# A change to a kernel

A Trainium2 kernel in Tile. Each change is traced through the code before it is run; then its result is given, and at the end why.

## The inputs

From the reference program:

~~~python
D_MODEL = 2048
BATCH = 1
SEQ = 512
DEPTH = 1
MIX_WIDTH = D_MODEL
ATTN_WIDTH = MIX_WIDTH // 2
LRU_WIDTH = MIX_WIDTH - ATTN_WIDTH
HEAD_DIM = 64
N_Q_HEADS = ATTN_WIDTH // HEAD_DIM
N_KV_HEADS = 4
Q_PER_KV = N_Q_HEADS // N_KV_HEADS
WINDOW = 128
BLOCK = 128
ROPE_THETA = 10000.0
LRU_BLOCK = 64
N_LRU_BLOCKS = LRU_WIDTH // LRU_BLOCK
CONV_WIDTH = 4
CONV_PAD_LEFT = 2
CONV_PAD_RIGHT = CONV_WIDTH - 1 - CONV_PAD_LEFT
LRU_C = 8.0
PEER_HEADS = 8
PEER_QDIM = 256
PEER_HALF = PEER_QDIM // 2
N_KEYS = 128
N_EXPERTS = N_KEYS * N_KEYS
PEER_TOPK = 16
PEER_CHUNK = 128
EPS = 1e-6
NEG = -1e30
Q_COLS = N_Q_HEADS * HEAD_DIM
KV_COLS = N_KV_HEADS * HEAD_DIM
IN_COLS = Q_COLS + 2 * KV_COLS + 2 * LRU_WIDTH
kernel_name = "hymba_swa_rglru_peer_encoder"
~~~

The reference program's inputs, by name, type and shape:

~~~text
x: float32 [1, 512, 2048]
g_mix: float32 [1, 2048]
w_in: float32 [1, 2048, 3584]
sink: float32 [1, 16]
conv_w: float32 [1, 4, 1024]
conv_b: float32 [1, 1024]
fwd_wa: float32 [1, 16, 64, 64]
fwd_ba: float32 [1, 1024]
fwd_wx: float32 [1, 16, 64, 64]
fwd_bx: float32 [1, 1024]
fwd_lam: float32 [1, 1024]
bwd_wa: float32 [1, 16, 64, 64]
bwd_ba: float32 [1, 1024]
bwd_wx: float32 [1, 16, 64, 64]
bwd_bx: float32 [1, 1024]
bwd_lam: float32 [1, 1024]
g_attn_out: float32 [1, 1024]
g_lru_out: float32 [1, 1024]
w_out: float32 [1, 2048, 2048]
g_ffn: float32 [1, 2048]
w_pq: float32 [1, 2048, 2048]
sub_k1: float32 [1, 8, 128, 128]
sub_k2: float32 [1, 8, 128, 128]
u_emb: float32 [1, 16384, 2048]
v_emb: float32 [1, 16384, 2048]
g_final: float32 [2048]
~~~

## The kernel

This version passes the check below. Parts that the changes do not touch are left out, as marked.

~~~python
from contextlib import ExitStack
import numpy as np
import concourse.bass as bass
import concourse.tile as tile
from concourse import mybir
from concourse._compat import with_exitstack
F32 = mybir.dt.float32
F32R = mybir.dt.float32r
I32 = mybir.dt.int32
U32 = mybir.dt.uint32
AF = mybir.ActivationFunctionType
ALU = mybir.AluOpType
AX = mybir.AxisListType
PSUM = bass.MemoryType.PSUM
DRAM = bass.MemoryType.DRAM
S = 512
D = 2048
KD = D // 128
NT = S // 128
# ... lines 20 to 24 left out
NH = 8
TOPK = 16
NSLOT = NH * TOPK
# ... lines 28 to 32 left out
NBA = 32
NBB = 16
NB1 = NBA + NBB
TD = DW - NB1
TB = 28
NTB = TD // TB
PR = 8
NP = NBLK // PR
LEAD = 1
# ... lines 42 to 47 stand in the diff
C_CB = 48
C_BA = 56
C_BX = 72
C_LAM = 88
C_GA = 104
C_GB = 112
NCOL = 120
def stage_plan():
# ... lines 56 to 62 stand in the diff
    for n in range(len(G_STEPS)):
        if n == 2:
            tasks += [("lists", 2)]
# ... lines 66 to 80 stand in the diff
            t = tasks.pop(0)
            if t[0] == "g":
                cost, arg = ((1.37, 2.2, 1.22), (2.06, 0.6, 1.22))[t[1] % 2], t[1]
            elif t[0] == "pre":
# ... lines 85 to 100 stand in the diff
        hooks.append(cur)
    nbg = -(-len(hooks) // 4)
    hooks += [[] for _ in range(4 * nbg - len(hooks))]
    lead0 = nbg + N_TRANS
    done, runs, order = lead0, [], [("u", b) for b in range(lead0)]
    order += [("w", b) for b in range(PR + LEAD)]
    for g in range(NP - 1):
        b0 = (g + 1) * PR
        r = NBLK - done if g == NP - 2 else min(max(3, b0 + PR + LEAD - done), NBLK - done)
        todo, run = list(range(b0 + LEAD, b0 + PR)), []
        if g:
            order.append(("w", b0))
        for i in range(r):
# ... lines 114 to 116 left out
            run.append(now)
            order += [("w", b) for b in now] + [("u", done + i)]
        assert not todo or todo == [NBLK - 1]
        order += [("w", b) for b in todo]
        done += r
        runs.append(run)
    seen, spilled = [], set()
    for kind, b in order:
        if kind == "u":
            seen.append(b)
        elif b < seen[-1] - 1:
            spilled.add(b)
    return hooks, lead0, runs, spilled
@with_exitstack
def tile_encoder(
    ctx: ExitStack,
    tc: tile.TileContext,
    x: bass.AP,
    xt: bass.AP,
    cols: bass.AP,
    w1: bass.AP,
    w2: bass.AP,
    gw: bass.AP,
    sink: bass.AP,
    w_out: bass.AP,
    w_pq: bass.AP,
    sk: bass.AP,
    u_t: bass.AP,
    u_emb: bass.AP,
    v_emb: bass.AP,
    v_t: bass.AP,
    g_ffn: bass.AP,
    g_final: bass.AP,
    ident: bass.AP,
    iota: bass.AP,
    rope: bass.AP,
    mask: bass.AP,
    out: bass.AP,
):
    nc = tc.nc
    V, A, P, T = nc.vector, nc.scalar, nc.gpsimd, nc.tensor
    def pool(name, bufs=1, side="left", **kw):
        es = ExitStack()
        p = es.enter_context(tc.tile_pool(name=name, bufs=bufs, side=side, reuse_waits="tile", **kw))
# ... lines 161 to 163 left out
    hooks, lead0, runs, spilled = stage_plan()
    const, _ = pool("const")
    rawp, _ = pool("raw", bufs=3)
    hip, _ = pool("hi", bufs=2)
    lop, _ = pool("lo", bufs=2)
    stat, _ = pool("stat", bufs=2)
    psA = ctx.enter_context(tc.tile_pool(name="psA", bufs=4, space=PSUM))
    psB = ctx.enter_context(tc.tile_pool(name="psB", bufs=2, space=PSUM))
    psC = ctx.enter_context(tc.tile_pool(name="psC", bufs=2, space=PSUM))
    dram = ctx.enter_context(tc.tile_pool(name="dram", bufs=1, space=DRAM))
# ... lines 174 to 180 stand in the diff
    eps_sb = const.tile([128, 1], F32, name="eps_sb")
    cols_sb = const.tile([128, NCOL], F32, name="cols_sb")
    def col(c):
        return cols_sb[:, c:c + 1]
    srcs = []
    w1_order = [0, 2]
    for ct in range(2, 8):
        w1_order += [2 * ct - 3, 2 * ct]
    w1_order += [13, 15]
    for i in w1_order:
        srcs.append((w1[i], "p k c -> p (k c)"))
    for c in (2, 0, 1):
        for kq in range(4):
            srcs.append((w2[c, kq], "p k c -> p (k c)"))
    for half in (1, 0):
        for c in range(4):
            for kq in range(2):
                srcs.append((w_out[c, 2 * half + kq], "p k c -> p (k c)"))
    for c in range(4):
        for kq in range(4):
            srcs.append((w_pq[c, kq], "p k c -> p (k c)"))
# ... lines 202 to 217 left out
    st = {"next": 0, "split": 0, "xp": None, "defer": False}
# ... lines 219 to 221 left out
    def load(i):
# ... lines 223 to 225 left out
        raw = rawp.tile([128, D], F32, tag="raw", name="raw")
# ... lines 227 to 231 left out
    def split(i):
        load(i)
        raw = raws.pop(i)
        if i < N3 and i % 3 == 2:
            hi = st["xp"].tile([128, D], F32R, tag="hi", name="hi")
            lo = st["xp"].tile([128, D], F32R, tag="lo", name="lo")
        else:
            hi = hip.tile([128, D], F32R, tag="hi", name="hi")
            lo = lop.tile([128, D], F32R, tag="lo", name="lo")
        A.copy(hi, raw)
        pend_lo.append((P if i in on_pool else None if i in on_both else V, lo, raw, hi))
# ... lines 243 to 247 left out
    def flush_lo():
        while pend_lo:
            e, lo, raw, hi = pend_lo.pop(0)
            for en, c in ((e, slice(0, D)),) if e else ((V, slice(0, D // 2)), (P, slice(D // 2, D))):
                en.tensor_tensor(lo[:, c], raw[:, c], hi.bitcast(F32)[:, c], op=ALU.subtract)
            if st["defer"]:
                load(st["split"] + 2)
    def ahead(n):
        while st["split"] < min(st["next"] + n, len(srcs)):
            split(st["split"])
            st["split"] += 1
    def take(n=2):
        ahead(min(n, N3 - st["next"]) if st["next"] + 2 < N3 else min(n, 2))
        i = st["next"]
        st["next"] += 1
        return parts.pop(i)
# ... lines 264 to 267 left out
    def rstd_of(ssq, n, w=1):
        r = stat.tile([128, w], F32, tag=f"rstd{w}", name="rstd")
        A.activation(out=r, in_=ssq, func=AF.Sqrt, scale=1.0 / n, bias=eps_sb)
        V.reciprocal(out=r, in_=r)
# ... lines 272 to 276 left out
    xsp, xs_close = pool("xs", bufs=4, side="right")
# ... lines 278 to 281 left out
    rstd = const.tile([128, NT], F32, name="rstd")
    rstd8 = const.tile([128, NT], F32, name="rstd8")
    rstdb = const.tile([128, NT], F32, name="rstdb")
    rstda = const.tile([128, NT], F32, name="rstda")
    sums = const.tile([128, 2, NB1], F32, name="sums")
# ... lines 287 to 297 left out
    P.dma_start(out=id_sb, in_=ident)
# ... lines 299 to 307 left out
    P.memset(ones, 1.0)
    V.tensor_scalar(out=nl, in0=lam, scalar1=-1.0, scalar2=None, op0=ALU.mult)
    V.tensor_tensor(sg, lam, nl, op=ALU.min)
    A.activation(out=sg, in_=sg, func=AF.Sigmoid)
    V.tensor_scalar(out=hb, in0=cols_sb[:, C_BA:C_BA + 32], scalar1=0.5, scalar2=None, op0=ALU.mult)
    V.tensor_scalar(out=t1, in0=sg, scalar1=-1.0, scalar2=2.0, op0=ALU.mult, op1=ALU.add)
    V.reciprocal(out=t1, in_=t1)
    V.tensor_tensor(t1, t1, sg, op=ALU.mult)
    V.tensor_tensor(t2, t1, t1, op=ALU.mult)
    V.tensor_scalar(out=sp2, in0=t2, scalar1=1.0 / 17, scalar2=None, op0=ALU.mult)
    for n in (15, 13, 11, 9, 7, 5, 3):
        V.scalar_tensor_tensor(out=sp2, in0=sp2, scalar=1.0 / n, in1=t2, op0=ALU.add, op1=ALU.mult)
    V.scalar_tensor_tensor(out=sp2, in0=sp2, scalar=1.0, in1=t1, op0=ALU.add, op1=ALU.mult)
    V.tensor_scalar(out=nl, in0=nl, scalar1=0.0, scalar2=None, op0=ALU.max)
    V.scalar_tensor_tensor(out=sp2, in0=sp2, scalar=2.0, in1=nl, op0=ALU.mult, op1=ALU.add)
    V.tensor_scalar(out=sp2, in0=sp2, scalar1=2.0, scalar2=None, op0=ALU.mult)
    V.tensor_scalar(out=sp4, in0=sp2, scalar1=-2.0, scalar2=None, op0=ALU.mult)
# ... lines 325 to 339 left out
    for tt in range(NT):
        raw = xsp.tile([128, D], F32, tag="xs", name="xs")
        nc.sync.dma_start(out=raw, in_=x[tt * 128:(tt + 1) * 128, :])
        A.activation(out=raw, in_=raw, func=AF.Square, accum_out=ssq[:, tt:tt + 1])
# ... lines 344 to 347 left out
    V.tensor_scalar(out=rstd8, in0=r4, scalar1=HD ** -0.5, scalar2=None, op0=ALU.mult)
    xs_close()
    V.memset(sums, 0.0)
    V.tensor_reduce(out=sums[:, 0, 0:NBA], in_=id_sb.rearrange("p (q t) -> p t q", q=4), op=ALU.add, axis=AX.X)
    V.tensor_reduce(out=sums[:, 1, NBA:NB1], in_=id_sb.rearrange("p (q t) -> p t q", q=8), op=ALU.add, axis=AX.X)
    V.tensor_reduce(out=pick8, in_=id_sb.rearrange("p (q t) -> p q t", q=8), op=ALU.add, axis=AX.X)
# ... lines 354 to 364 left out
        P.dma_start(out=t[0:64, :, 0:64], in_=gw[ct, 0:64])
        P.dma_start(out=t[64:128, :, 64:128], in_=gw[ct, 64:128])
# ... lines 367 to 369 left out
    for tt in range(NT):
        rb = lru2.tile([128, 128], F32, tag="rb", name="rb", bufs=NT)
        V.tensor_scalar(out=rb, in0=id_sb, scalar1=0.0, scalar2=rstd[:, tt:tt + 1], op0=ALU.mult, op1=ALU.add)
# ... lines 373 to 384 left out
        V.tensor_scalar(out=cv, in0=xrp[:, 0:S], scalar1=col(C_CW + ct), scalar2=col(C_CB + ct),
                        op0=ALU.mult, op1=ALU.add)
# ... lines 387 to 393 left out
            p = psA.tile([128, S], F32, tag="A", name=f"ps_gate{g}")
# ... lines 395 to 444 left out
        V.tensor_tensor(h, q[0][0], q[1][0], op=ALU.add)
        hs[ct] = h
    def lru_gelu(ct):
        A.activation(out=gls[ct], in_=gls[ct], func=AF.Gelu_apprx_tanh)
    def lru_out(ct):
        y, gl = hs.pop(ct), gls.pop(ct)
        V.tensor_tensor(y, y, gl, op=ALU.mult)
# ... lines 452 to 457 left out
        A.activation(out=ylh[:, ct, :], in_=y, func=AF.Copy, scale=col(C_GB + ct))
        V.scalar_tensor_tensor(out=yll[:, ct, :], in0=y, scalar=col(C_GB + ct),
                               in1=ylh[:, ct, :].bitcast(F32), op0=ALU.mult, op1=ALU.subtract)
    def gate_in(ct, ps):
        gl = lru2.tile([128, S], F32, tag="gl", name="gl", bufs=2)
        V.tensor_tensor(gl, ps, rbc, op=ALU.mult)
        gls[ct] = gl
    w01 = [take(2), take(2)]
    ps_0, ps_1 = [psA.tile([128, S], F32, tag="A", name="ps_cm") for _ in range(2)]
# ... lines 467 to 472 left out
    for tt in range(NT):
# ... lines 474 to 505 left out
        for kq in range(c_units):
# ... lines 507 to 529 left out
    for tt in range(NT):
# ... lines 531 to 547 left out
    P.dma_start(out=rope_sb, in_=rope)
    P.dma_start(out=mask_sb, in_=mask)
    P.dma_start(out=sink_sb, in_=sink.to_broadcast([128, NQ]))
    def do_rope(src, nh, tt, dst):
# ... lines 552 to 554 left out
        x1, x2 = s4[:, :, 0, :], s4[:, :, 1, :]
        a = rop.tile([128, nh, 32], F32, tag="ra", name="ra")
        b = rop.tile([128, nh, 32], F32, tag="rb", name="rb")
        V.tensor_tensor(a, x1, bc(0), op=ALU.mult)
        P.tensor_tensor(b, x2, bc(1), op=ALU.mult)
# ... lines 560 to 562 left out
        V.tensor_tensor(a2, x2, bc(0), op=ALU.mult)
        P.tensor_tensor(b2, x1, bc(1), op=ALU.mult)
# ... lines 565 to 572 left out
        A.activation(out=s[:, 0:256], in_=ps[:, 0:256], func=AF.Copy, scale=rstd[:, tt:tt + 1])
        A.activation(out=vt[:, tt, :], in_=ps[:, 256:512], func=AF.Copy, scale=rstd[:, tt:tt + 1])
# ... lines 575 to 582 left out
        A.activation(out=s, in_=ps, func=AF.Copy, scale=rstd8[:, tt:tt + 1])
# ... lines 584 to 589 left out
    _, ps = next(gen)
# ... lines 591 to 594 left out
        for kq, ps in gen:
# ... lines 596 to 601 left out
    ps_l0 = [psA.tile([128, 512], F32, tag="A", name=f"ps_l{tt}") for tt in range(NT)]
# ... lines 603 to 606 left out
        for tt in range(NT):
# ... lines 608 to 616 left out
    x20p, _ = pool("x20")
# ... lines 618 to 621 left out
    x2 = [x20p.tile([128, D], F32, name="x2_0")]
    for tt in (3, 2, 1):
        x2.insert(1, x2p.tile([128, D], F32, name=f"x2_{tt}"))
    yah = yta.tile([128, 8, S], F32R, name="yah")
    yal = yta.tile([128, 8, S], F32R, name="yal")
    for tt in range(NT):
        P.dma_start(out=x2[tt], in_=x[tt * 128:(tt + 1) * 128, :])
# ... lines 629 to 645 left out
        V.tensor_reduce(out=m, in_=s[:, :, 0:nk], op=ALU.max, axis=AX.X)
        V.tensor_tensor(m, m, skv, op=ALU.max)
        V.tensor_tensor(es, skv, m, op=ALU.subtract)
        V.tensor_scalar(out=m, in0=m, scalar1=-1.0, scalar2=None, op0=ALU.mult)
        return dict(n=n, pr=pr, s=s, m=m, es=es, k0=k0, nk=nk)
    def att_exp(f):
        s, m, es, nk = f["s"], f["m"], f["es"], f["nk"]
        den = att.tile([128, 2], F32, tag="den", name="den", bufs=4)
        A.activation(out=es, in_=es, func=AF.Exp)
        for hh in range(2):
            A.activation(out=s[:, hh, 0:nk], in_=s[:, hh, 0:nk], func=AF.Exp, bias=m[:, hh:hh + 1],
                         accum_out=den[:, hh:hh + 1])
        f["den"] = den
    def att_tr(f):
# ... lines 660 to 662 left out
        for hh in range(2):
# ... lines 664 to 668 left out
            f["p"].append(p)
    def att_pv(f):
# ... lines 671 to 677 left out
        V.tensor_tensor(den, den, es, op=ALU.add)
        V.reciprocal(out=den, in_=den)
        if pr == 0:
            y_cur[n] = att1.tile([128, 8, 2, HD], F32, tag="ya", name="y_att")
        V.tensor_tensor(y_cur[n][:, pr], ps[:, 0:128].rearrange("p (a b) -> p a b", a=2),
                        den.unsqueeze(2).to_broadcast([128, 2, HD]), op=ALU.mult)
    def att_out(n):
        y = y_cur.pop(n).rearrange("p a b c -> p (a b c)")
        for q in range(2):
            jk = att1.tile([128, 512], F32, tag="jk", name="jk")
            A.activation(out=jk, in_=y[:, q * 512:(q + 1) * 512], func=AF.Square, accum_out=ssqh[:, n, q:q + 1])
        return n, y
    def att_yt(n, y, q):
# ... lines 691 to 694 left out
        V.tensor_tensor(yt, pt.rearrange("p (j t) -> p j t", j=4),
                        cols_sb[:, C_GA + 4 * q:C_GA + 4 * q + 4].unsqueeze(2).to_broadcast([128, 4, 128]),
                        op=ALU.mult)
        d = (slice(None), slice(4 * q, 4 * q + 4), slice(n * 128, (n + 1) * 128))
        A.copy(yah[d], yt)
        V.tensor_tensor(yal[d], yt, yah[d].bitcast(F32), op=ALU.subtract)
    def att_gen():
        prev = []
        outs = []
        for n in range(NT):
            for pr in range(8):
                f = att_scores(n, pr)
                prev.append(f)
                yield
# ... lines 709 to 711 left out
                yield
                if len(prev) > 3:
                    g = prev.pop(0)
# ... lines 715 to 718 left out
                yield
                while outs:
                    att_yt(*outs.pop(0))
                    yield
        att_pv(prev[0])
        att_tr(prev[1])
        yield
        att_tr(prev[2])
        att_pv(prev[1])
        yield
        att_pv(prev[2])
        o = att_out(NT - 1)
        yield
        att_yt(*o, 0)
        yield
        att_yt(*o, 1)
    def add_tile0(c, tt, p, r):
        d = x2[tt][:, c * 512:(c + 1) * 512]
        V.scalar_tensor_tensor(out=d, in0=p, scalar=r[:, tt:tt + 1], in1=d, op0=ALU.mult, op1=ALU.add)
    ag = att_gen()
    for c in range(4):
        ps = ps_l0 if c == 0 else [psA.tile([128, 512], F32, tag="A", name=f"ps_l{tt}") for tt in range(NT)]
        for kq in range(2):
            if c == 0 and kq == 0:
                continue
            hi, lo = take()
            for kk in range(4):
                k = 4 * kq + kk
                cc = slice(kk * 512, (kk + 1) * 512)
                for tt in range(NT):
                    d = slice(tt * 128, (tt + 1) * 128)
# ... lines 750 to 752 left out
                    next(ag, None)
    for _ in ag:
        pass
    V.tensor_reduce(out=ssqa, in_=ssqh, op=ALU.add, axis=AX.X)
    ra4 = rstd_of(ssqa, 1024, NT)
# ... lines 758 to 762 left out
    xnp, _ = pool("xn", side="right")
    H1 = xnp.tile([128, KD, DW], F32R, name="H1")
    L1 = xnp.tile([128, KD, DW], F32R, name="L1")
    uap, _ = pool("ua", bufs=3, side="right")
    gbp, gb_close = pool("gb", side="right")
    gbc = gbp.tile([128, D], F32, name="gbc")
    P.dma_start(out=gbc, in_=g_ffn.to_broadcast([128, D]))
    sq4 = gbp.tile([128, NT, 4], F32, name="sq4")
    jk4 = gbp.tile([128, 512], F32, name="jk4")
    def sq_piece(c, tt):
        A.activation(out=jk4, in_=x2[tt][:, c * 512:(c + 1) * 512], func=AF.Square, accum_out=sq4[:, tt, c:c + 1])
    def add_tile(c, tt, p, r):
        d = x2[tt][:, c * 512:(c + 1) * 512]
        V.scalar_tensor_tensor(out=d, in0=p, scalar=r[:, tt:tt + 1], in1=d, op0=ALU.mult, op1=ALU.add)
        sq_piece(c, tt)
    def norm_tile(tt):
        xn = gbp.tile([128, D], F32, tag="xn", name="xn", bufs=3)
        sq = stat.tile([128, 1], F32, tag="sqx", name="sqx")
        V.tensor_reduce(out=sq, in_=sq4[:, tt, :], op=ALU.add, axis=AX.X)
        r = rstd_of(sq, D)
        if tt:
            A.dma_start(out=x2d[(tt - 1) * 128:tt * 128, :], in_=x2[tt])
        h0, h1 = slice(0, 1024), slice(1024, 2048)
        V.scalar_tensor_tensor(out=xn[:, h0], in0=x2[tt][:, h0], scalar=r, in1=gbc[:, h0],
                               op0=ALU.mult, op1=ALU.mult)
# ... lines 788 to 797 stand in the diff
            for j in range(4):
                T.transpose(pt[:, j * 128:(j + 1) * 128], xn[:, (4 * q + j) * 128:(4 * q + j + 1) * 128], id_sb)
            if tt == 0:
                hd, ld = H0[:, 4 * q:4 * q + 4, :], L0[:, 4 * q:4 * q + 4, :]
            else:
                d = slice((tt - 1) * 128, tt * 128)
                hd, ld = H1[:, 4 * q:4 * q + 4, d], L1[:, 4 * q:4 * q + 4, d]
            p3 = pt.rearrange("p (j t) -> p j t", j=4)
            A.copy(hd, p3)
            V.tensor_tensor(ld, p3, hd.bitcast(F32), op=ALU.subtract)
    def mm_z(tt, w, kq):
        d = slice(tt * 128, (tt + 1) * 128)
        for kk in range(4):
            k, cc = 4 * kq + kk, slice(kk * 512, (kk + 1) * 512)
# ... lines 812 to 815 left out
    for c in range(3):
        for kq, ps in piece(2, xsl(yah), xsl(yal)):
# ... lines 818 to 820 left out
        for tt in range(NT):
            add_tile(c, tt, ps[tt], rstda)
    wz.append(take(1))
    order = (1, 2, 3, 0)
    ps_z = {}
    for tt, p, tag in ((1, psB, "B"), (2, psB, "B"), (0, psA, "A"), (3, psA, "A")):
        ps_z[tt] = p.tile([128, 512], F32, tag=tag, name=f"ps_z{tt}")
    mm_z(1, wz[0], 0)
    mm_z(2, wz[0], 0)
    mm_z(1, wz[1], 1)
# ... lines 831 to 836 stand in the diff
    ahead(1)
    xnt_tile(2, xn2)
    mm_z(3, wz[1], 1)
    late = {2: (3, add_norm(3))}
    mm_z(0, wz[1], 1)
    late[3] = (0, add_norm(0))
    yta_close()
    x2_close()
    lst, _ = pool("lst")
    idx1 = lst.tile([128, NB1], I32, name="idx1")
    gate1 = lst.tile([128, NB1], F32, name="gate1")
    lst2, lst2_close = pool("lst2")
    h0p, h0_close = pool("h0")
    idx = lst.tile([128, NSLOT], I32, name="idx")
    gate0 = lst.tile([128, NSLOT], F32, name="gate0")
    ef = lst2.tile([128, NSLOT], F32, name="ef")
    io_sb = lst2.tile([128, 128], F32, name="io_sb")
    P.dma_start(out=io_sb, in_=iota)
    rep1 = lst2.tile([128, 128], F32, name="rep1")
# ... lines 856 to 859 left out
    i1f = lst2.tile([128, NT, NSLOT], F32, name="i1f")
    i2f = lst2.tile([128, NT, NSLOT], F32, name="i2f")
    gts = lst2.tile([128, NT, NSLOT], F32, name="gts")
    H0 = h0p.tile([128, KD, 128], F32R, name="H0")
    L0 = h0p.tile([128, KD, 128], F32R, name="L0")
    def piece_hook(tt):
        if tt in late:
            xnt_tile(*late.pop(tt))
    def xh_of(t0, t1):
        return lambda k, tt: t0[:, k, :] if tt == 0 else t1[:, k, (tt - 1) * 128:tt * 128]
    pieces0 = piece(4, xh_of(H0, H1), xh_of(L0, L1), order)
    next(pieces0)
    gb_close()
    xnp, _ = pool("xn0", side="right")
    gat, _ = pool("gat", bufs=4, side="right")
    rt1, rt1_close = pool("rt1")
    rt2, rt2_close = pool("rt2", bufs=2)
    sk_sb = rt1.tile([128, 16, 128], F32, name="sk_sb")
    P.dma_start(out=sk_sb, in_=sk)
    io16 = io_sb[:, 0:16].unsqueeze(1).to_broadcast([128, 32, 16])
# ... lines 880 to 895 left out
    def route_tr():
        if queue:
            c, tt, q = queue.pop(0)
            qt = rt1.tile([128, 4, 128], F32, tag="qt", name="qt")
            transposes(q, 4, qt)
            cur["sc"] = (c, tt, qt)
    def route_sc():
        if "sc" in cur:
            c, tt, qt = cur.pop("sc")
# ... lines 905 to 907 left out
            sc = rt2.tile([128, 4, 128], F32, tag="sc", name="sc", bufs=1)
            A.copy(sc.rearrange("p a b -> p (a b)"), ps)
# ... lines 910 to 912 left out
            top16([(sc[:, j, :], tv[:, j, :], ti[:, j, :]) for j in range(4)])
            V.tensor_copy(tf, ti)
            cur["pair"] = (c, tt, tv, tf)
    def route_pair():
        if "pair" not in cur:
            return
        c, tt, tv, tf = cur.pop("pair")
        v4 = tv.rearrange("p (h s) k -> p h s k", s=2)
        V.tensor_tensor(cand[:, :, 0:64].rearrange("p h (a b) -> p h a b", a=4),
                        v4[:, :, 0, 0:4].unsqueeze(3).to_broadcast([128, 2, 4, 16]),
                        v4[:, :, 1, :].unsqueeze(2).to_broadcast([128, 2, 4, 16]), op=ALU.add)
        V.tensor_tensor(cand[:, :, 64:112].rearrange("p h (b a) -> p h b a", b=3)[:, :, :, 0:12],
                        v4[:, :, 0, 4:16].unsqueeze(2).to_broadcast([128, 2, 3, 12]),
                        v4[:, :, 1, 0:3].unsqueeze(3).to_broadcast([128, 2, 3, 12]), op=ALU.add)
        pos = rt2.tile([128, 2, 16], U32, tag="pos", name="pos")
        h0 = 2 * c * 16
        top16([(cand[:, h, :], gts[:, tt, h0 + 16 * h:h0 + 16 * h + 16], pos[:, h, :]) for h in range(2)])
# ... lines 930 to 933 left out
        V.tensor_scalar(out=pa[:, 0, :], in0=pos2, scalar1=4, scalar2=None, op0=ALU.logical_shift_right)
        V.tensor_scalar(out=pa[:, 1, :], in0=pos2, scalar1=15, scalar2=None, op0=ALU.bitwise_and)
        V.tensor_copy(pf, pa)
        V.scalar_tensor_tensor(out=ab[:, 2, :], in0=pf[:, 1, :], scalar=4.0, in1=pf[:, 0, :],
                               op0=ALU.add, op1=ALU.subtract)
        V.scalar_tensor_tensor(out=ab[:, 0, :], in0=pf[:, 0, :], scalar=3.5, in1=ab[:, 2, :],
                               op0=ALU.is_ge, op1=ALU.mult)
        P.tensor_tensor(ab[:, 1, :], pf[:, 1, :], ab[:, 0, :], op=ALU.subtract)
        P.tensor_tensor(ab[:, 0, :], pf[:, 0, :], ab[:, 0, :], op=ALU.add)
        fs = []
        for s, dst in ((0, i1f), (1, i2f)):
            eq = rt2.tile([128, 32, 16], F32, tag=f"eq{s}", name="eq")
            P.tensor_tensor(eq, ab[:, s, :].unsqueeze(2).to_broadcast([128, 32, 16]), io16, op=ALU.subtract)
            fs.append((dst[:, tt, h0:h0 + 32], eq, tf, s))
        cur["pick"] = fs
    def route_sum():
        for d, eq in cur.pop("sum", ()):
            V.tensor_reduce(out=d, in_=eq, op=ALU.add, axis=AX.X)
    def route_pick():
        if "pick" not in cur:
            return
        fs = cur.pop("pick")
        for d, eq, tf, s in fs:
            A.activation(out=eq, in_=eq, func=AF.Abs)
            A.activation(out=eq, in_=eq, func=AF.Relu, scale=-1.0, bias=1.0)
            for h in range(2):
                P.tensor_tensor(eq[:, 16 * h:16 * h + 16, :], eq[:, 16 * h:16 * h + 16, :],
                                tf[:, 2 * h + s, :].unsqueeze(1).to_broadcast([128, 16, 16]), op=ALU.mult)
        cur["sum"] = [(d, eq) for d, eq, tf, s in fs]
    def route_hook(kq, n):
        if n == -1:
            route_pair()
            flush_lo()
            route_sum()
        elif n == 0:
            route_tr()
        elif n == 1:
            route_sc()
# ... lines 972 to 982 stand in the diff
    sms = {}
    def softmax_a(t0, t1):
        g3 = gts[:, t0:t1, :].rearrange("p t (h k) -> p (t h) k", h=NH)
        n = (t1 - t0) * NH
        sm = lst2.tile([128, n], F32, name=f"sm{t0}")
        sms[t0] = (g3, n, sm)
        V.tensor_reduce(out=sm, in_=g3, op=ALU.max, axis=AX.X)
        V.tensor_tensor(g3, g3, sm.unsqueeze(2).to_broadcast([128, n, TOPK]), op=ALU.subtract)
        A.activation(out=gts[:, t0:t1, :], in_=gts[:, t0:t1, :], func=AF.Exp)
    def softmax_b(t0):
        g3, n, sm = sms.pop(t0)
        V.tensor_reduce(out=sm, in_=g3, op=ALU.add, axis=AX.X)
        V.reciprocal(out=sm, in_=sm)
        V.tensor_tensor(g3, g3, sm.unsqueeze(2).to_broadcast([128, n, TOPK]), op=ALU.mult)
    def g_lists(tt):
        lt = lst2.tile([128, 3, 128], F32, tag="lt", name="lt", bufs=2)
        pt = psC.tile([128, 512], F32, tag="C", name="pt_l")
        for j, src in enumerate((i1f, i2f, gts)):
            T.transpose(pt[:, j * 128:(j + 1) * 128], src[:, tt, :], id_sb)
        A.copy(lt.rearrange("p a b -> p (a b)"), pt[:, 0:384])
        return lt
    lts = {}
    acts = {}
    def u_block(b, hook=None, beside=None):
# ... lines 1007 to 1010 left out
        for k in range(KD):
            c = slice(k * 128, (k + 1) * 128)
            mm3(ps[:, 0:TD], hi[:, c], lo[:, c], H1[:, k, NB1:], L1[:, k, NB1:], k == 0, k == KD - 1)
            if hook and k % 4 == 3:
                flush_lo()
                hook()
        ga = uap.tile([128, TD], F32, tag="ga", name="ga")
        A.activation(out=ga, in_=ps[:, 0:TD], func=AF.Gelu_apprx_tanh)
        if b in ad_at:
# ... lines 1020 to 1091 stand in the diff
        V.tensor_tensor(o, io_sb.unsqueeze(1).to_broadcast([128, NB, 128]),
                        lt[:, j, ta:ta + NB].unsqueeze(2).to_broadcast([128, NB, 128]), op=ALU.is_equal)
        return o
    def g_onehots(n):
        if n < len(G_STEPS):
            tm, ta = G_STEPS[n]
            As[n] = g_one(lts[tm], ta, 0)
            if n % 2 == 0:
                V.tensor_tensor(As[n], As[n], lts[tm][:, 2, ta:ta + NB].unsqueeze(2).to_broadcast([128, NB, 128]),
                                op=ALU.mult)
        n -= 1
        if 0 <= n < len(G_STEPS):
            tm, ta = G_STEPS[n]
            Bs[n] = g_one(lts[tm], ta, 1)
            if n % 2:
                for t in range(NB):
                    A.activation(out=As[n][:, t, :], in_=As[n][:, t, :], func=AF.Copy,
                                 scale=lts[tm][:, 2, ta + t:ta + t + 1])
    def flush_evac(keep=1):
        while len(evac) > keep:
            stg, o, ps, dst = evac.pop(0)
# ... lines 1113 to 1115 left out
    def g_step(n):
        flush_evac()
        g_onehots(n + G_AHEAD + 1)
        tt, ta = G_STEPS[n]
        B, Ao = Bs.pop(n), As.pop(n)
        at, o = divmod((tt - 1) * 128 + ta - NB1, TB)
        if o == 0:
            gst["stg"] = gst["p"].tile([128, NBLK, TB], F32, tag="stg", name="stg")
        ps = psA.tile([128, NB, 128], F32, tag="A", name="ps_G")
        for t in range(NB):
            T.matmul(ps[:, t, :], B[:, t, :], Ao[:, t, :], start=True, stop=True)
# ... lines 1127 to 1138 stand in the diff
        prs = [psC.tile([128, 512], F32, tag="C", name=f"pt_r{g}") for g in range(2)]
        for pr, r in zip(prs, (slice(0, NBA), slice(NBA, NB1))):
            for j, src in enumerate((ef[r], gts[r, 1, :])):
                T.matmul(pr[:, 128 * j:128 * j + 128], rep1[r, :], src, start=True, stop=True)
        p4 = prs[0][:, 0:256].rearrange("p (a m q) -> p a q m", a=2, q=4)
        for q in range(4):
            r = slice(NBA * q, NBA * (q + 1))
            V.tensor_copy(idx1[r, 0:32], p4[r, 0, q, :])
            V.tensor_copy(gate1[r, 0:32], p4[r, 1, q, :])
        tmp = rt2.tile([128, 4, 128], F32, tag="sc", name="tmp8", bufs=1)
        t3 = tmp[:, 0:2, :].rearrange("p a (m q) -> p (a m) q", q=8)
        V.tensor_tensor(t3, prs[1][:, 0:256].rearrange("p (m q) -> p m q", q=8),
                        pick8.unsqueeze(1).to_broadcast([128, 32, 8]), op=ALU.mult)
        t1 = rt2.tile([128, 4, 16], F32, tag="tv", name="tmp1")
# ... lines 1153 to 1162 stand in the diff
        h0_close()
        gst["oh"], gst["oh_close"] = pool("oh")
        gst["p"], gst["close"] = pool("gst", bufs=2)
# ... lines 1166 to 1172 stand in the diff
        hk = iter(hooks[4 * b:4 * b + 4])
        def hook():
            for name, arg in next(hk):
                do[name](arg)
        u_block(b, hook)
    flush_evac(0)
    gst["close"]()
    gst["oh_close"]()
    lst2_close()
    accp, _ = pool("acc")
    wp, _ = pool("w", bufs=PR + LEAD)
    gp, _ = pool("G", bufs=2)
    grp, _ = pool("gr", bufs=3)
    acc = accp.tile([128, KD, TD], F32, name="acc")
# ... lines 1187 to 1189 left out
    def reload():
        if back:
            b = back.pop(0)
# ... lines 1193 to 1198 left out
    def weigh(b):
        G, j = Gs[b // GRP], b % GRP
        ga = back_t.pop(b) if b in back_t else acts.pop(b)
# ... lines 1202 to 1206 left out
        V.tensor_tensor(Wl, ga, Wh.bitcast(F32), op=ALU.subtract)
# ... lines 1208 to 1212 left out
    due = {"now": 0.0, "per": (2 * (NSLOT + NB1) - ticks["n"]) / (2 * NBLK - PR - lead0 + N_TRANS)}
    late_ev = []
    def beside(ws=(), gather=True):
        if gather:
            due["now"] += due["per"]
        if due["now"] >= 1.0:
            due["now"] -= 1.0
            next(gg, None)
        flush_lo()
        while late_ev:
            v_evict(*late_ev.pop(0))
        for b in ws:
            weigh(b)
        while due["now"] >= 1.0:
            due["now"] -= 1.0
            next(gg, None)
    for i in range(N_TRANS):
        ws = ((), (), (), range(3), range(3, 6), range(6, PR + LEAD))[i]
        u_block(lead0 - N_TRANS + i, beside=lambda: beside(ws))
        if i == 0:
            for _ in range(3):
# ... lines 1234 to 1237 left out
    def v_unit(g, c, ws, gather=True):
# ... lines 1239 to 1241 left out
        for s in range(2):
            ps = psA.tile([128, 512], F32, tag="A", name="ps_v")
            for j in range(PR):
                cc = slice(j * 256 + s * 128, j * 256 + s * 128 + 128)
# ... lines 1246 to 1249 left out
            pss.append(ps)
        return pss
    def v_evict(g, c, pss):
        for s, ps in enumerate(pss):
            d = acc[:, 2 * c + s, :]
            if g == 0:
                A.copy(d, ps[:, 0:TD])
            else:
                V.tensor_tensor(d, ps[:, 0:TD], d, op=ALU.add)
    gf_t = {}
    def final_gen():
        gf_t["sq"] = stat.tile([128, NT + 1, 4], F32, name="sqf")
        o1 = gat.tile([128, D], F32, tag="gat", name="o1")
        gf_t["o"] = [gat.tile([128, D], F32, tag="gat", name="o") for _ in DEN[1:]]
        A.dma_start(out=o1[0:NB1], in_=x2d[0:NB1, :])
        xv = H1.rearrange("p k t -> p (k t)").bitcast(F32)
        gf_t["xr"] = []
        for i, (r0, n) in enumerate(DEN):
            v = xv[:, i * D:(i + 1) * D]
            nc.sync.dma_start(out=v[0:n], in_=x2d[r0:r0 + n, :])
            gf_t["xr"].append(v)
        yield
        for c in range(4):
            d = slice(c * 512, (c + 1) * 512)
            ps = psC.tile([128, 512], F32, tag="C", name="ps_1")
            T.matmul(ps[0:NB1], sums[:, 0, :], out1["acc"][:, d], start=True, stop=False)
            T.matmul(ps[0:NB1], sums[:, 1, :], x2[0][:, d], start=False, stop=True)
            V.tensor_tensor(o1[0:NB1, d], ps[0:NB1], o1[0:NB1, d], op=ALU.add)
            if c == 1:
                yield
        gf_t["gf"] = gf = xnp.tile([128, D], F32, tag="x", name="gf")
        P.dma_start(out=gf, in_=g_final.to_broadcast([128, D]))
        A.dma_start(out=x2[0], in_=x0d)
        yield
        for o, i, r0, n in ((o1, 1, 128, NB1), (x2[0], 0, 0, 128)):
            for c in range(4):
                d = slice(c * 512, (c + 1) * 512)
                jk = jk_tile()
                A.activation(out=jk[0:n], in_=o[0:n, d], func=AF.Square, accum_out=gf_t["sq"][0:n, i, c:c + 1])
            r = out_rstd(i, n)
            yield
            V.scalar_tensor_tensor(out=o[0:n], in0=o[0:n], scalar=r[0:n], in1=gf[0:n], op0=ALU.mult, op1=ALU.mult)
            nc.sync.dma_start(out=out[r0:r0 + n, :], in_=o[0:n])
            if i == 1:
                gf_t["o"].append(gat.tile([128, D], F32, tag="gat", name="o"))
            yield
# ... lines 1296 to 1298 left out
    def out_rstd(i, n):
        sq = stat.tile([128, 1], F32, tag="sqx", name="sqo")
        V.tensor_reduce(out=sq[0:n], in_=gf_t["sq"][0:n, i, :], op=ALU.add, axis=AX.X)
        r = stat.tile([128, 1], F32, tag="rstd1", name="rstd")
        A.activation(out=r[0:n], in_=sq[0:n], func=AF.Sqrt, scale=1.0 / D, bias=eps_sb[0:n])
        V.reciprocal(out=r[0:n], in_=r[0:n])
        return r
    DEN = ((NB1, 128 - NB1), (128, 128), (256, 128))
    def out_piece(i, c, o, n):
        d = slice(c * 512, (c + 1) * 512)
        jk = jk_tile()
        A.activation(out=jk[0:n], in_=o[0:n, d], func=AF.Square, accum_out=gf_t["sq"][0:n, i, c:c + 1])
# ... lines 1311 to 1314 left out
        V.tensor_scalar(out=o[0:n, h0], in0=o[0:n, h0], scalar1=r[0:n], scalar2=None, op0=ALU.mult)
        nc.sync.dma_start(out=out[r0:r0 + n, h0], in_=o[0:n, h0])
        A.activation(out=o[0:n, h1], in_=o[0:n, h1], func=AF.Copy, scale=r[0:n])
        A.dma_start(out=out[r0:r0 + n, h1], in_=o[0:n, h1])
    def final(q):
        d = slice(q * 512, (q + 1) * 512)
        for i, (r0, n) in enumerate(DEN):
            t0 = r0 - NB1
# ... lines 1323 to 1350 left out
    for _ in fin:
# ... lines 1352 to 1354 left out
    for i, (r0, n) in enumerate(DEN):
        out_tile(2 + i, gf_t["o"][i], 128 + r0, n)
def _layout(inp):
# ... lines 1358 to 1370 left out
    ], axis=1)
# ... lines 1372 to 1397 left out
    r["mask"] = np.concatenate([np.where(j >= i, 0.0, NEG), np.zeros((128, 128)), np.where(j <= i, 0.0, NEG)],
                               axis=1).astype(f)
# ... lines 1400 to 1403 left out
def kernel(**inputs):
# ... lines 1405 to 1409 left out
    for name in _INS:
        a = lay[name]
        arrays[f"in_{name}_dram"] = a
        args.append(nc.dram_tensor(f"in_{name}_dram", a.shape, mybir.dt.from_np(a.dtype), kind="ExternalInput").ap())
    for i, (shape, dtype) in enumerate(_OUTS):
        dt = mybir.dt.from_np(np.dtype(dtype))
        args.append(nc.dram_tensor(f"out_{i}_dram", shape, dt, kind="ExternalOutput").ap())
# ... lines 1417 to 1420 left out
~~~

## The check

Each version is built for the chip and then run in the instruction-level simulator with its race detector on. The run must end, and the outputs must be finite and agree with the reference within bounds. A version can fail by a data race, a semaphore race, a deadlock, NaN or inf, wrong values, a read of memory that it has not written, or a refusal by the build. The simulator fills memory that was never written with NaN and refuses most reads of bytes that still belong to an earlier tile. Tile gives a tile its slot at its first write; tiles of one tag take their slots in the order in which the code first writes them, while other ready work may be reordered; a deadlock over slots is found when the kernel is built.

## Change 1, to the kernel above

~~~diff
--- before.py
+++ after.py
@@ -42,6 +42,7 @@
 NB = 4
 G_AHEAD = 3
 N_TRANS = 6
+P5_TICKS = ((2, 1), (3, 0), (3, 1))
 G_STEPS = [(tt, t) for tt in range(1, NT) for t in range(NB1 if tt == 1 else 0, 128, NB)]
 C_GMIX = 0
 C_CW = 16
@@ -56,7 +57,7 @@
     tr, sc, pick = ("tr", 0.0, 0.6, 0.6), ("sc", 6.8, 0.6, 1.3), ("pick", 0.0, 2.5, 0.0)
     pair, total = ("pair", 5.5, 0.0, 0.0), ("sum", 1.4, 0.0, 0.0)
     tasks = [tr, pair, total, sc, pick, pair, total, pick, tr, sc, total,
-             ("soft_a", 0, 0.9), ("soft_b", 0, 1.5), ("prime", 0.0, 0.0, 0.0), pair, pick, tr, sc, total,
+             ("t0", 3), pair, pick, tr, sc, total,
              ("soft_a", 1, 0.9), ("soft_b", 1, 1.0), pair, pick, ("rep", 1.6, 0.0, 1.4), tr, sc, total,
              pair, pick, ("lists", 1), total, ("soft_a", 2, 1.7), ("free", 0.0, 0.0, 0.0), ("soft_b", 2, 1.7)]
     tasks += [("pre", m) for m in range(G_AHEAD + 1)]
@@ -66,15 +67,15 @@
         if G_STEPS[min(n + G_AHEAD + 2, len(G_STEPS) - 1)] == (3, 0):
             tasks += [("lists", 3)]
         tasks += [("g", n)]
-    hooks, ticks_on, since = [], False, 0.0
-    pe, dve, act = 0.0, 4.0, 0.0
+    hooks, since = [], 0.0
+    pe, dve, act = 0.0, 8.0, 0.0
     while tasks:
         if len(hooks) % 4 == 0:
             dve, act = dve + 2.35, act + 2.4
         pe += 1.94
         cur = []
         while tasks and max(dve, act) <= pe:
-            if ticks_on and since >= (1.8 if tasks[0][0] != "g" else 2.4):
+            if since >= (1.8 if tasks[0][0] != "g" else 2.4):
                 cur.append(("tick", None))
                 dve, since = dve + 2.35, 0.0
                 continue
@@ -85,16 +86,15 @@
                 cost, arg = (1.8, 0.6, 0.0), t[1]
             elif t[0] == "lists":
                 cost, arg = (0.0, 0.5, 0.9), t[1]
+            elif t[0] == "t0":
+                cost, arg = (1.8, 0.3, 0.0), t[1]
             elif t[0] in ("soft_a", "soft_b"):
                 cost, arg = (t[2], 0.5, 0.0), t[1]
             else:
                 cost, arg = t[1:], None
             cur.append((t[0], arg))
             dve, act, pe = dve + cost[0], act + cost[1], pe + cost[2]
-            if t[0] == "prime":
-                ticks_on, since = True, -6.0
-            if ticks_on:
-                since += cost[0]
+            since += cost[0]
             if t[0] in ("tr", "soft_a", "lists", "pair") or t[0] == "g" and t[1] % 2:
                 break
         dve, act = max(dve, pe - 2), max(act, pe - 2)
@@ -174,7 +174,7 @@
     gd = dram.tile([128, NTB, NBLK, TB], F32, name="gd")
     x2d = dram.tile([DW, D], F32, name="x2d")
     x0d = dram.tile([128, D], F32, name="x0d")
-    xnd = dram.tile([128 + NB1, D], F32, name="xnd")
+    xnd = dram.tile([3, 128, D], F32, name="xnd")
     ad = dram.tile([len(spilled), 128, TD], F32, name="ad")
     ad_at = {b: i for i, b in enumerate(sorted(spilled))}
     id_sb = const.tile([128, 128], F32, name="id_sb")
@@ -788,10 +788,12 @@
         A.activation(out=xn[:, h1], in_=x2[tt][:, h1], func=AF.Copy, scale=r)
         P.tensor_tensor(xn[:, h1], xn[:, h1], gbc[:, h1], op=ALU.mult)
         if tt == 0:
-            P.dma_start(out=xnd[0:128, :], in_=xn)
-        if tt == 1:
-            P.dma_start(out=xnd[128:128 + NB1, :], in_=xn[0:NB1, :])
+            P.dma_start(out=xnd[0], in_=xn)
         return xn
+    def replicate(xn):
+        for i, r0, n in ((1, 0, NBA), (2, NBA, NBB)):
+            for q in range(128 // n):
+                nc.sync.dma_start(out=xnd[i, n * q:n * (q + 1), :], in_=xn[r0:r0 + n, :])
     def xnt_tile(tt, xn, p0=psB, t0="B"):
         for q in range(4):
             pt = (p0, psC)[q % 2].tile([128, 512], F32, tag=(t0, "C")[q % 2], name="pt_x")
@@ -831,6 +833,7 @@
     xn1 = add_norm(1)
     mm_z(2, wz[1], 1)
     xn2 = add_norm(2)
+    replicate(xn1)
     mm_z(3, wz[0], 0)
     xnt_tile(1, xn1, psA, "A")
     mm_z(0, wz[0], 0)
@@ -972,11 +975,96 @@
         else:
             route_pick()
     st["defer"] = True
+    ticks = {"n": 0}
+    def step():
+        ticks["n"] += 1
+        next(gg, None)
+    def tile0(c):
+        d = slice(32 * c, 32 * c + 32)
+        g = gts[:, 0, d].rearrange("p (h k) -> p h k", k=TOPK)
+        sm = lst2.tile([128, 2], F32, tag="sm_t", name="sm_t", bufs=2)
+        V.scalar_tensor_tensor(out=ef[:, d], in0=i1f[:, 0, d], scalar=128.0, in1=i2f[:, 0, d],
+                               op0=ALU.mult, op1=ALU.add)
+        V.tensor_copy(idx[:, d], ef[:, d])
+        V.tensor_reduce(out=sm, in_=g, op=ALU.max, axis=AX.X)
+        V.tensor_tensor(g, g, sm.unsqueeze(2).to_broadcast([128, 2, TOPK]), op=ALU.subtract)
+        A.activation(out=gts[:, 0, d], in_=gts[:, 0, d], func=AF.Exp)
+        V.tensor_reduce(out=sm, in_=g, op=ALU.add, axis=AX.X)
+        V.reciprocal(out=sm, in_=sm)
+        V.tensor_tensor(gate0[:, d].rearrange("p (h k) -> p h k", k=TOPK), g,
+                        sm.unsqueeze(2).to_broadcast([128, 2, TOPK]), op=ALU.mult)
+        if c == 0:
+            next(gg)
+    def gather_gen():
+        a_t, w_t = {}, {}
+        xs_t = {}
+        def load_x(h):
+            xs_t["x"] = t = xnp.tile([128, D], F32, tag="x", name="xng")
+            P.dma_start(out=t, in_=xnd[max(0, h - NH + 1)])
+        def issue(kind, h, k):
+            s = h * TOPK + k
+            ix = idx[:, s:s + 1] if h < NH else idx1[:, s - NSLOT:s - NSLOT + 1]
+            g = gat.tile([128, D], F32, tag="gat", name="g" + kind)
+            P.indirect_dma_start(out=g, out_offset=None, in_=u_emb if kind == "u" else v_emb,
+                                 in_offset=bass.IndirectOffsetOnAxis(ap=ix, axis=0))
+            return g
+        def u_step(g, h, k):
+            if k == 0:
+                a_t[h] = lst.tile([128, TOPK], F32, tag="act", name="act", bufs=2)
+            V.scalar_tensor_tensor(out=g, in0=g, scalar=1.0, in1=xs_t["x"], op0=ALU.mult, op1=ALU.mult,
+                                   accum_out=a_t[h][:, k:k + 1])
+            if k == TOPK - 1:
+                act_step(h)
+        def act_step(h):
+            w = lst.tile([128, TOPK], F32, tag="w", name="w", bufs=3)
+            A.activation(out=w, in_=a_t.pop(h), func=AF.Gelu_apprx_tanh)
+            gt = gate0[:, h * TOPK:(h + 1) * TOPK] if h < NH else gate1[:, (h - NH) * TOPK:(h - NH + 1) * TOPK]
+            V.tensor_tensor(w, w, gt, op=ALU.mult)
+            w_t[h] = w
+        def v_step(g, h, k):
+            wk = w_t[h][:, k:k + 1]
+            if h == NH and k == 0:
+                out1["acc"] = xnp.tile([128, D], F32, tag="x", name="acc1")
+            d = out1["acc"] if h in (NH, NH + 1) else x2[0]
+            if h >= NH and k == 0 and h != NH + 1:
+                V.tensor_scalar(out=d, in0=g, scalar1=wk, scalar2=None, op0=ALU.mult)
+            else:
+                V.scalar_tensor_tensor(out=d, in0=g, scalar=wk, in1=d, op0=ALU.mult, op1=ALU.add)
+            if h == NH - 1 and k == TOPK - 1:
+                P.dma_start(out=x0d, in_=x2[0])
+        seq = []
+        for h in range(NH):
+            seq += [f for k in range(TOPK) for f in (("u", h, k), ("v", h - 1, k)) if f[1] >= 0]
+        seq += [("v", NH - 1, k) for k in range(6)]
+        for h in (NH, NH + 1):
+            for k in range(TOPK):
+                seq += [("u", h, k)]
+                if k in (5, 11):
+                    seq += [("v", NH - 1, 6 + 2 * (h - NH) + (k > 5))]
+        seq += [("v", NH - 1, k) for k in range(10, TOPK)]
+        seq += [("u", NH + 2, k) for k in range(TOPK)]
+        seq += [("v", h, k) for h in (NH, NH + 1, NH + 2) for k in range(TOPK)]
+        load_x(0)
+        tiles = [issue(*f) for f in seq[:3]]
+        yield
+        for n, (kind, h, k) in enumerate(seq):
+            if n + 3 < len(seq):
+                tiles.append(issue(*seq[n + 3]))
+            (u_step if kind == "u" else v_step)(tiles.pop(0), h, k)
+            if (kind, h) == ("v", NH - 1) and k in (0, 10):
+                load_x(NH + k // 10)
+            yield
+    out1 = {}
+    gg = gather_gen()
     for c in range(4):
         pc = pieces0 if c == 0 else piece(4, xh_of(H0, H1), xh_of(L0, L1), hook=route_hook)
         for kq, ps in pc:
             flush_lo()
-        for tt in order if c == 0 else range(NT):
+            if c and kq == 2:
+                tile0(c - 1)
+            if (c, kq) in P5_TICKS:
+                step()
+        for tt in range(NT):
             q = rt1.tile([128, 512], F32, tag=f"q{tt}", name=f"q{tt}")
             A.copy(q, ps[tt])
             queue.append((c, tt, q))
@@ -1020,72 +1108,6 @@
             A.dma_start(out=ad[ad_at[b]], in_=ga)
         else:
             acts[b] = ga
-    def gather_gen():
-        a_t, w_t = {}, {}
-        xs_t = {}
-        def load_x(h):
-            xs_t["x"] = t = xnp.tile([128, D], F32, tag="x", name="xng")
-            if h == 0:
-                A.dma_start(out=t, in_=xnd[0:128, :])
-            else:
-                r0, n = (128, NBA) if h == NH else (128 + NBA, NBB)
-                for q in range(128 // n):
-                    A.dma_start(out=t[n * q:n * (q + 1)], in_=xnd[r0:r0 + n, :])
-        def issue(kind, h, k):
-            s = h * TOPK + k
-            ix = idx[:, s:s + 1] if h < NH else idx1[:, s - NSLOT:s - NSLOT + 1]
-            g = gat.tile([128, D], F32, tag="gat", name="g" + kind)
-            P.indirect_dma_start(out=g, out_offset=None, in_=u_emb if kind == "u" else v_emb,
-                                 in_offset=bass.IndirectOffsetOnAxis(ap=ix, axis=0))
-            return g
-        def u_step(g, h, k):
-            if k == 0:
-                a_t[h] = lst.tile([128, TOPK], F32, tag="act", name="act", bufs=2)
-            V.scalar_tensor_tensor(out=g, in0=g, scalar=1.0, in1=xs_t["x"], op0=ALU.mult, op1=ALU.mult,
-                                   accum_out=a_t[h][:, k:k + 1])
-            if k == TOPK - 1:
-                act_step(h)
-        def act_step(h):
-            w = lst.tile([128, TOPK], F32, tag="w", name="w", bufs=3)
-            A.activation(out=w, in_=a_t.pop(h), func=AF.Gelu_apprx_tanh)
-            gt = gate0[:, h * TOPK:(h + 1) * TOPK] if h < NH else gate1[:, (h - NH) * TOPK:(h - NH + 1) * TOPK]
-            V.tensor_tensor(w, w, gt, op=ALU.mult)
-            w_t[h] = w
-        def v_step(g, h, k):
-            wk = w_t[h][:, k:k + 1]
-            if h == NH and k == 0:
-                out1["acc"] = xnp.tile([128, D], F32, tag="x", name="acc1")
-            d = out1["acc"] if h in (NH, NH + 1) else x2[0]
-            if h >= NH and k == 0 and h != NH + 1:
-                V.tensor_scalar(out=d, in0=g, scalar1=wk, scalar2=None, op0=ALU.mult)
-            else:
-                V.scalar_tensor_tensor(out=d, in0=g, scalar=wk, in1=d, op0=ALU.mult, op1=ALU.add)
-            if h == NH - 1 and k == TOPK - 1:
-                A.dma_start(out=x0d, in_=x2[0])
-        seq = []
-        for h in range(NH):
-            seq += [f for k in range(TOPK) for f in (("u", h, k), ("v", h - 1, k)) if f[1] >= 0]
-        seq += [("v", NH - 1, k) for k in range(6)]
-        for h in (NH, NH + 1):
-            for k in range(TOPK):
-                seq += [("u", h, k)]
-                if k in (5, 11):
-                    seq += [("v", NH - 1, 6 + 2 * (h - NH) + (k > 5))]
-        seq += [("v", NH - 1, k) for k in range(10, TOPK)]
-        seq += [("u", NH + 2, k) for k in range(TOPK)]
-        seq += [("v", h, k) for h in (NH, NH + 1, NH + 2) for k in range(TOPK)]
-        load_x(0)
-        tiles = [issue(*f) for f in seq[:3]]
-        yield
-        for n, (kind, h, k) in enumerate(seq):
-            if n + 3 < len(seq):
-                tiles.append(issue(*seq[n + 3]))
-            (u_step if kind == "u" else v_step)(tiles.pop(0), h, k)
-            if (kind, h) == ("v", NH - 1) and k in (0, 10):
-                load_x(NH + k // 5)
-            yield
-    out1 = {}
-    gg = gather_gen()
     As, Bs, evac, gst = {}, {}, [], {}
     def g_one(lt, ta, j):
         o = gst["oh"].tile([128, NB, 128], F32, tag="AB"[j], name="oh" + "AB"[j], bufs=G_AHEAD + 2 - j)
@@ -1127,12 +1149,7 @@
         evac.append((gst["stg"], o, ps, gd[:, at] if o + NB == TB else None))
     def soft_b(t0):
         softmax_b(t0)
-        if t0 == 0:
-            V.tensor_copy(gate0, gts[:, 0, :])
-            V.scalar_tensor_tensor(out=ef, in0=i1f[:, 0, :], scalar=128.0, in1=i2f[:, 0, :],
-                                   op0=ALU.mult, op1=ALU.add)
-            V.tensor_copy(idx, ef)
-        elif t0 == 1:
+        if t0 == 1:
             V.scalar_tensor_tensor(out=ef[0:NB1], in0=i1f[0:NB1, 1, :], scalar=128.0, in1=i2f[0:NB1, 1, :],
                                    op0=ALU.mult, op1=ALU.add)
     def rep_lists():
@@ -1153,10 +1170,6 @@
         V.tensor_reduce(out=t1[:, 0:2, :].rearrange("p a b -> p (a b)"), in_=t3, op=ALU.add, axis=AX.X)
         V.tensor_copy(idx1[:, 32:48], t1[:, 0, :])
         V.tensor_copy(gate1[:, 32:48], t1[:, 1, :])
-    ticks = {"n": 0}
-    def step():
-        ticks["n"] += 1
-        next(gg, None)
     def free_rt():
         rt2_close()
         rt1_close()
@@ -1166,7 +1179,7 @@
     do = {"pair": lambda _: route_pair(), "sum": lambda _: route_sum(), "tr": lambda _: route_tr(), "sc": lambda _: route_sc(),
           "pick": lambda _: route_pick(), "soft_a": lambda t: softmax_a(t, (1, 2, 4)[t]),
           "soft_b": soft_b, "free": lambda _: free_rt(), "g": g_step, "tick": lambda _: step(),
-          "prime": lambda _: next(gg), "rep": lambda _: rep_lists(), "pre": g_onehots, "lists": lambda t: lts.update({t: g_lists(t)})}
+          "t0": tile0, "rep": lambda _: rep_lists(), "pre": g_onehots, "lists": lambda t: lts.update({t: g_lists(t)})}
     flush_lo()
     psS[:] = [psA, "A"]
     for b in range(lead0 - N_TRANS):
~~~

### Trace

1. Hunks in order.
 - `P5_TICKS` is new: three (c, kq) pairs.
 - `stage_plan`: soft_a 0, soft_b 0 and prime give way to `("t0", 3)`. Ticks run from the start, and `dve` starts at 8.0.
 - `xnd` becomes [3, 128, D] in DRAM.
 - `norm_tile` writes only `xnd[0]`. The new `replicate` issues sync DMAs from `xn1`.
 - `replicate(xn1)` is called after `add_norm(2)`.
 - Router: `step`, `tile0` and `gather_gen` move above the piece loop. `tile0` uses tag "sm_t" (lst2, [128,2], 2 slots) and writes `ef`, `idx`, `gts`, `gate0`. `load_x` and the `x0d` store now go on P, and the `load_x` argument is `NH + k // 10`. The c == 0 evacuation runs in `range(NT)`.
 - `soft_b`, `do` and the old definitions are trimmed.

2. Does every name exist at its first use? `tile0` calls `next(gg)` only for c == 0, which happens inside the piece loop, and `gg = gather_gen()` stands above that loop. `ticks`, `out1`, `idx`, `gate0`, `ef`, `gat`, `lst` and `x2` all exist earlier. `xnp` was rebound by `xnp, _ = pool("xn0", side="right")` before the generator runs. `idx1` and `gate1` are allocated earlier too. The removed key "prime" has no remaining task, and "t0" is in `do`.

3. Contents of `xnd`. For (1, 0, 32), q = 0..3 writes rows 0:32, 32:64, 64:96 and 96:128 from `xn[0:32]`. For (2, 32, 16), q = 0..7 writes 16-row groups from `xn[32:48]`. All 128 rows of planes 1 and 2 are covered. The old load put `xnd[128:160]` four times into the tile, and `xnd[160:176]` eight times, which is the same data.
 The read is `xnd[max(0, h - NH + 1)]`: h = 0 gives 0, h = 8 gives 1, h = 9 gives 2. The caller passes k = 0 → 8 and k = 10 → 9, so planes 1 and 2. The old `k // 5` gave 10 for the second case, so both ends changed together. Indices match.

4. Can the reads overtake the writes? The writes sit on Pool and sync queues, and the reads are on Pool. The Trainium skill's DMA page says two DMAs on one queue are not ordered by it, so a completion wait is required. `xnd` is a tile of the `dram` pool, so its RAW edges are tracked and get waits. The same holds for `x0d`, written by P from `x2[0]`, which v_step (NH+2, 0) overwrites afterwards. That WAR edge is on a tile too.

5. Slot question for xn: `bufs=3` with four tiles in the order 1, 2, 3, 0. Tile 0's first write needs an earlier xn tile released, such as xn1, and xn1's readers are now also 12 sync DMAs. `replicate(xn1)` is emitted before `add_norm(3)` and `add_norm(0)`, so the release depends only on earlier work. For their data, those DMAs wait for the multiplies on xn1. No cycle. `gb_close` comes after `next(pieces0)`, and the reused bytes under xn0 and gat wait on tile releases.

6. Is tile 0's routing for column group c-1 complete when `tile0(c - 1)` runs at kq == 2? The body of `piece` is left out. The late transposes fired by `piece_hook` are likely emitted by `next(pieces0)` before `gb_close`, so a yield likely follows its kq's work.
 By hand for c = 1: the queue holds (0,0), (0,1), (0,2), (0,3).
 - kq 0: tr and sc of (0,0).
 - kq 1: n = -1 pairs it, then the pick runs; (0,1) is popped.
 - kq 2: n = -1 runs `route_sum`, writing `i1f` and `i2f[:, 0, 0:32]`.
 Then `tile0(0)` reads them. With the old order (1, 2, 3, 0) tile 0 would have been last; `for tt in range(NT)` is what makes this work. The first pair writes `gts[:, 0, 0:32]` at kq 1.
 For c = 2 and 3 the queue again holds exactly four items, since four were popped in the previous piece, so the timing repeats.

7. Column group 3 runs from the task list. Left after c = 3: cur["pair"] = (2,3), cur["sum"] = (2,2), and queue (3,0)..(3,3). The tasks give tr (3,0); pair (2,3); sum (2,2); sc (3,0); pick (2,3); pair (3,0); sum (2,3); pick (3,0); tr, sc (3,1); sum (3,0); then t0 3. All inputs are written. Tile 1's sequence up to soft_a 1 is unchanged.

8. `tile0` arithmetic. d = 32c..32c+32 is two heads of 16, matching `h0 = 2 * c * 16`. g is [128,2,16] and sm is [128,2]. The order max, subtract, exp, sum, reciprocal, product is the old per-head softmax. The maximum index is 127·128+127 = 16383, exact in fp32. `ef` is later overwritten only in rows 0:48 by `soft_b(1)`, after `idx` was copied. All operands are SBUF on V or A.

9. Do gathers run ahead of `idx`? The prime issues (u,0,0..2) right after `idx[:, 0:32]`. Step n issues seq[n+3]. The steps at (2,1), (3,0) and (3,1) issue seq[3..5], still head 0. Head 2 first appears at 16+32 = 48, and head 6 at 16+5·32 = 176. Before `t0` the plan holds only a handful of ticks: the listed costs before it are pair 5.5, sum 1.4, sc 6.8 and their repeats, under 40 µs of DVE at one tick per 1.8 or more. So index 176 is far off, and head 2's indices exist since c = 2. Heads NH and up need `rep`, positions beyond 256. The 84 g steps, at about 1.7 µs roughly 42 ticks, come after `rep`; only the few ticks among the routing tasks and the three early steps come before it, so none is reached before `rep`.

10. Ring of gathered tiles: gat has 4 slots. At step n tile n+3 is issued while n..n+2 are live; the slot freed is n-1's, whose reader is already emitted. Tag "x" has one slot: `load_x(NH)` follows all (u,7,k), `load_x(NH+1)` at v k = 10 follows the u of NH and NH+1, and acc1 follows all u of NH+2. Moving loads to Pool puts a slot wait in front of later gathers, but it is met by V steps whose gathers were issued earlier. No cycle.

11. Evacuation order for c = 0: ScalarE copies ps[0] first. The copies depend only on matmuls already emitted, and each q{tt} tag is separate. This could cost delay at most.

12. Plan lengths. `lead0`, `runs` and `spilled` are recomputed from the same function and `ad` is sized from it. `due["per"]` subtracts `ticks["n"]`, now including the three early steps; the total 2·(128+48) = 352 equals len(seq). The assertion `not todo or todo == [NBLK - 1]` depends on lines 114 to 116, left out. A plausible `lead0` still has done = b0 + 9 near the end (121 at g = 13), so the last groups are unaffected.

13. Space: sm_t adds two small slots and sm0 goes away, about 32 bytes more. xn0 and gat were already open beside rt1 and rt2. The total cannot be formed.

14. Weighing: no fault followed. The riskiest access is `tile0(c - 1)` reading `i1f[:, 0, d]` at kq 2. It is closed by the `range(NT)` order together with `route_sum()` at n == -1. Second is the replicated `xnd` read, closed by DRAM tile tracking. Residual doubt lies in the recomputed plan's assertion and in space. The forecast is a pass.

Verdict before the run: it passes the check (chance of passing: 84 in 100).

### Result

The version passed the check.

## Why change 1 passed

A near version read memory that it had not written, or went out of bounds:

~~~text
RuntimeError: Attempt to read data for sbuf tensor i1f_4923 (id: 604) accessed memory that's potentially conflicting with
  - x2_3_2587 (line 624, id: 315)
~~~

From that version to this one:

~~~diff
--- before.py
+++ after.py
@@ -43,5 +43,5 @@
 G_AHEAD = 3
 N_TRANS = 6
-P5_TICKS = ((2, 2), (3, 0), (3, 2))
+P5_TICKS = ((2, 1), (3, 0), (3, 1))
 G_STEPS = [(tt, t) for tt in range(1, NT) for t in range(NB1 if tt == 1 else 0, 128, NB)]
 C_GMIX = 0
@@ -1061,5 +1061,5 @@
         for kq, ps in pc:
             flush_lo()
-            if c and kq == 1:
+            if c and kq == 2:
                 tile0(c - 1)
             if (c, kq) in P5_TICKS:
~~~

The weakest place is `tile0(c - 1)`, which reads `i1f[:, 0, d]` and `i2f[:, 0, d]` in the middle of the router's pipeline. Those bytes are written only by `route_sum()`, two `kq` steps after the `route_tr()` of the same tile.

In piece c = 1:
- kq 0 runs tr and sc for (0,0).
- kq 1 pairs it at `n == -1`; the sum is tried there but `cur` holds none yet, and `route_pick()` fills `cur["sum"]` afterwards.
- kq 2 at `n == -1` runs `route_sum()`, whose reduction writes `i1f[:, 0, 0:32]`.

The call under `if c and kq == 2:` follows that write in program order, so Tile sees a read after a write. `for tt in range(NT)` in the c == 0 evacuation makes tile 0 the first queue entry.

The near version called `tile0` at `kq == 1`, one step before the sum. The read of `i1f` then had no earlier writer. Its message names `i1f_4923` against `x2_3_2587`, whose pool was closed by `x2_close()` before the lists were allocated: the bytes still belonged to that tile. Tile orders a read only after writes traced before it, so no wait could repair the read. The deciding rule, that most reads of bytes still belonging to an earlier tile are refused, stands under "The check"; the message shows it at work. The order itself comes from `route_hook`.

The trace in hindsight. The forecast was right. Step 6 decided it: the hand run puts the sum at kq 2 and so explains the near version's failure at kq 1. Step 7 does the same for the last column group.

One number in step 9 is false: "positions beyond 256". Heads 0 to 7 take 16 + 7·32 = 240 entries and six v entries follow, so ("u", NH, 0) stands at 246. The conclusion is unaffected.

Steps 6 and 12 leaned on left-out lines (the body of `piece`, the ordering in `stage_plan`), and step 13 could form no total. The pass settles the plan's assertion and the space for this build. The order of the `xnd` and `x0d` transfers on a chip is not run.

To carry over. When a consumer is moved into a software pipeline driven by hooks, run the hooks by hand for the first trip and check that the stage writing its operand, here `route_sum()`, is emitted before the call; one kq earlier there is no writer to wait for.
